# A change to a kernel

A Trainium2 kernel in raw Bass. Each change is traced through the code before it is run; then its result is given, and at the end why.

## The inputs

From the reference program:

~~~python
D_MODEL = 1024
BATCH = 1
SEQ = 256
DEPTH = 1
CHUNK = 64
Q_BLOCK = 128
N_MEM = 256
EPS = 1e-6
SB_HD = 128
SB_HEADS = D_MODEL // SB_HD
SB_W = SB_HEADS * SB_HD
ML_HEADS = 4
ML_HD = D_MODEL // ML_HEADS
ML_W = ML_HEADS * ML_HD
X_HEADS = 4
X_HD = D_MODEL // X_HEADS
X_W = X_HEADS * X_HD
CONV_W = 4
D_FF = 4 * D_MODEL
N_BRANCH = 3
IN_SIZES = (SB_W, SB_W, SB_W, ML_W, ML_W, ML_W, ML_W, ML_HEADS, ML_HEADS, X_W, N_BRANCH * D_MODEL)
IN_SPLITS = tuple(int(v) for v in np.cumsum(IN_SIZES)[:-1])
N_IN = int(sum(IN_SIZES))
HEAD_DIM = 64
N_ATT_HEADS = 12
ATT_WIDTH = N_ATT_HEADS * HEAD_DIM
DILATED_PATTERNS = ((128, 1), (512, 4), (2048, 16))
ATT_BLOCK = 128
SSM_EXPAND = 2
SSM_INNER = SSM_EXPAND * D_MODEL
SSM_HEAD_DIM = 64
SSM_HEADS = SSM_INNER // SSM_HEAD_DIM
SSM_GROUPS = 8
SSM_STATE = 128
SSM_CONV = 4
SSM_CHUNK = 128
CONV_DIM = SSM_INNER + 2 * SSM_GROUPS * SSM_STATE
FFN_HIDDEN = 4 * D_MODEL
N_BRANCHES = 2
IN_PROJ_WIDTH = sum(IN_SPLITS_2)
def setup_inputs(seed=0):
    out = dict(first_inputs(seed))
    for name, value in second_inputs(seed + 1).items():
        if name != "x":
            out[name + "_2"] = value
    return out
def setup_inputs(seed=0):
    import zlib
    import numpy as np
    out = dict(_drawn_inputs(seed))
    spreads = {}
    factors = {'g_mix': 3.634,
     'b_gate': 8.0,
     'conv_b': 64.0,
     'ml_norm_g': 40.872,
     'g_mem': 8.0,
     'q_norm_g': 8.0,
     'k_norm_g': 8.0,
     'g_mlp': 8.453,
     'b_gate_2': 200.0,
     'conv_b_2': 200.0,
     'norm_mix_pre_w_2': 8.0,
     'dt_bias_2': 3.97,
     'd_skip_2': 64.0,
     'ssm_norm_w_2': 64.0,
     'norm_mix_post_w_2': 64.0,
     'norm_ffn_pre_w_2': 64.0,
     'norm_ffn_post_w_2': 64.0,
     'a_log_2': 3.349}
    for name, (base, spread) in spreads.items():
        noise = np.random.default_rng([zlib.crc32(name.encode()), seed]).standard_normal(out[name].shape)
        drawn = base * np.exp(spread * noise) if base else spread * noise
        out[name] = jnp.asarray(drawn.astype(out[name].dtype))
    for name, factor in factors.items():
        out[name] = (out[name] * factor).astype(out[name].dtype)
    return out
~~~

## The kernel

This version passes the check below. Parts that the changes do not touch are left out, as marked.

~~~python
import concourse.bass as bass
from concourse import mybir
from contextlib import ExitStack
FP32 = mybir.dt.float32
FP32R = mybir.dt.float32r
ALU = mybir.AluOpType
ACT = mybir.ActivationFunctionType
AXX = mybir.AxisListType.X
P = 128
T = 256
D = 1024
KT = D // P
CW = 256
EPS = 1e-6
SLOTS = 3
STAGES = (("cross", 12), ("stick", 12), ("mlstm", 16), ("gx", 8), ("gs", 8), ("gm", 8), ("out", 4), ("up", 16),
          ("down", 16), ("att", 9), ("ssm", 24), ("ga", 8), ("gq", 12), ("out2", 4), ("up2", 16), ("down2", 16))
def unit_tables():
    base, filled = {}, []
    for name, n in STAGES:
        base[name] = len(filled)
        filled += [not (name.startswith("down") or name in ("gx", "gs", "gm", "ga", "gq")) for k in range(n)]
    before = [sum(filled[v] for v in range(u % SLOTS, u, SLOTS)) for u in range(len(filled))]
    return base, filled, before
BASE, FILLED, BANKED = unit_tables()
SBQ, SBK, SBV, MLQ, MLK, MLV, MLO, MLI = (n * D for n in range(8))
XQ = MLI + 8
GATE = XQ + D
AQ, AK, AV = 0, 768, 1536
SZ = 2304
SX = SZ + 2048
SB_ = SX + 2048
SC = SB_ + 1024
SDT = SC + 1024
GATE2 = SDT + 32
H0, M0, Y0 = 0, 8, 16
H2, M2 = M0, H0
YSB, YML, YX = Y0, Y0 + 8, Y0 + 16
YAT, YSS = Y0, Y0 + 6
U0 = 8
SQ = 4400
OPND = 40
TAB = 40 * KT + 20
PARAM_TILES = (
    (("conv_w_2", 128),),
    (("conv_w", 64), ("conv_b", 16), ("g_mix", 8), ("g_mem", 8), ("g_mlp", 8), ("ml_norm_g", 8),
     ("q_norm_g", 2), ("k_norm_g", 2), ("norm_mix_pre_w_2", 8)),
    (("conv_b_2", 32), ("ssm_norm_w_2", 16), ("norm_mix_post_w_2", 8),
     ("norm_ffn_pre_w_2", 8)),
)
# ... lines 51 to 53 left out
        at = 0
# ... lines 55 to 59 left out
    def __init__(self, eng, sem):
        self.eng, self.sem, self.n = eng, sem, 0
# ... lines 62 to 65 left out
def build(nc, a, out):
    ctx = ExitStack()
    with ctx:
        def sb(name, shape, dt=FP32):
            return ctx.enter_context(nc.sbuf_tensor(name, shape, dt))
        sems = {}
        def S(name):
            if name not in sems:
                sems[name] = ctx.enter_context(nc.semaphore(name))
            return sems[name]
        raw = sb("raw", [P, SLOTS, KT, CW])
        w_hi = sb("w_hi", [P, SLOTS, KT, CW], FP32R)
        w_lo = sb("w_lo", [P, SLOTS, KT, CW], FP32R)
        x_hi = sb("x_hi", [P, OPND, T], FP32R)
        x_lo = sb("x_lo", [P, OPND, T], FP32R)
        res = sb("res", [P, KT, T])
        mix = sb("mix", [P, KT, T])
        cst = sb("cst", [P, 3 * P + 2 * 384])
        ident, ones, later = (cst[:, n * P:(n + 1) * P] for n in range(3))
        strict3 = cst[:, 3 * P:3 * P + 384]
        incl3 = cst[:, 3 * P + 384:]
        pcol = sb("pcol", [P, 3 * P])
# ... lines 88 to 92 left out
        ps = ctx.enter_context(nc.psum_tensor("ps", [P, 8, 512], FP32))
        col = param_columns()
        def cells(at, *dims):
            n = 1
            for d in dims:
                n *= d
            v = arena[:, at:at + n]
            if len(dims) == 2:
                return v.rearrange("p (a b) -> p a b", a=dims[0])
            if len(dims) == 3:
                return v.rearrange("p (a b c) -> p a b c", a=dims[0], b=dims[1])
            return v
        def bank(b, *dims):
            v = ps[:, b, :]
            if len(dims) == 3:
                return v[:, 0:dims[0] * dims[1] * dims[2]].rearrange("p (a b c) -> p a b c", a=dims[0], b=dims[1])
            if len(dims) == 2:
                return v[:, 0:dims[0] * dims[1]].rearrange("p (a b) -> p a b", a=dims[0])
            return v[:, 0:dims[0]]
        def pc(name, k=0):
            return pcol[:, col[name] + k:col[name] + k + 1]
        def rows(t, at, n):
            return t[:, at:at + n, :]
        def need(eng, name, n):
            if n > 0:
                eng.wait_ge(S(name), n)
        eps = small[:, 0:1]
# ... lines 120 to 123 left out
        mem_row, mem_col = small[:, 384:640], small[:, 208:210]
        x_row = cells(7168, T)
# ... lines 126 to 132 left out
        w_in, w_in2 = a["w_in"][0], a["w_in_2"][0]
        def cols_of(w, k0, nk, at, n=CW):
            return w[k0 * P:(k0 + nk) * P, at:at + n].rearrange("(k p) n -> p k n", p=P)
        def halves(w, k0, at, nk=KT):
            h = nk // 2
            return [(cols_of(w, k0 + n, h, at), n, h, 0, CW) for n in (h, 0)]
        def load(eng, u, parts):
            s = u % SLOTS
            need(eng, f"w_split{s}", u // SLOTS)
            for src, k0, nk, c0, nc_ in parts:
                name = f"w_early{u}_{k0}" if u < 2 else f"w_in{s}"
                eng.dma_start(raw[:, s, k0:k0 + nk, c0:c0 + nc_], src).then_inc(S(name), 16)
        def split_hi(act, u):
            s, n = u % SLOTS, u // SLOTS
            act.wait_ge(S(f"w_in{s}"), n * 32 + (32 if s == 2 else 0))
            need(act, f"unit{s}", n)
            nc.scalar.copy(w_hi[:, s], raw[:, s]).then_inc(S(f"w_hi{s}"), 1)
        def split_lo(dve, u):
            s = u % SLOTS
            dve.wait_ge(S(f"w_hi{s}"), u // SLOTS + 1)
            nc.vector.tensor_tensor(w_lo[:, s], raw[:, s], w_hi[:, s].bitcast(FP32), ALU.subtract)\
                .then_inc(S(f"w_split{s}"), 1)
        def finished(eng, u):
            eng.wait_ge(S(f"unit{u % SLOTS}"), u // SLOTS + 1)
        def evacuated(eng, u):
            eng.wait_ge(S(f"bank{u % SLOTS}"), BANKED[u] + 1)
        def taken(u):
            return S(f"bank{u % SLOTS}")
        def unit_bank(u):
            return bank(u % SLOTS, 2, CW)
        def products(pe, u, o, at, tok, nk=KT, out_=None, start=True, stop=True, lo=None, k0=0):
            s = u % SLOTS
            dst = unit_bank(u)[:, o] if out_ is None else out_
            for k in range(k0, nk):
                if lo is not None:
                    name, before, per = lo
                    pe.wait_ge(S(name), before + k // per + 1)
                for m, (wt, xt) in enumerate(((w_hi, x_hi), (w_hi, x_lo), (w_lo, x_hi))):
                    if tok:
                        l, r = xt[:, at + k, o * P:(o + 1) * P], wt[:, s, k, :]
                    else:
                        l, r = wt[:, s, k, o * P:(o + 1) * P], xt[:, at + k, :]
                    last = nc.tensor.matmul(dst, l, r, start=start and k == 0 and m == 0,
                                            stop=stop and k == nk - 1 and m == 2)
            return last
# ... lines 178 to 186 left out
        memt = cells(5120, KT, T)
        c_kq, c_v, c_sq, c_r, c_kqn, c_p, c_pT = (cells(0, 4, T), cells(1024, 2, T), cells(1536, 4, T), cells(2560, 2, T),
                                                  cells(3072, 4, T), cells(4096, 2, T), cells(4608, 2, T))
# ... lines 190 to 197 left out
        def m_vo(j):
            return cells(1032 * (j % 2), 2, 516)
        def m_v(j, t):
            return m_vo(j)[:, t, 0:258]
        def m_o(j):
            return m_vo(j)[:, :, 258:514]
        def vo_banks(j):
            return sorted(U("mlstm", j, n, 4) % SLOTS for n in (2, 3))
        def m_num(t):
            return bank(4 + t, 258)
# ... lines 208 to 257 left out
        def U(stage, i, n=0, per=1):
            return BASE[stage] + per * i + n
        def cross_units(i):
            k, second, third = (U("cross", i, n, 3) for n in range(3))
            return (k, third, second) if i == 0 else (k, second, third)
        block = ctx.enter_context(nc.Block())
        @block.sync
        def _(sp):
            def quarters(dst, src, name):
                for n in (0, 4):
                    sp.dma_start(dst[:, n:n + 4], src[:, n:n + 4]).then_inc(S(f"{name}{n}"), 16)
            def wide_load(u, w, k0, at, nk=4):
                sp.wait_ge(S(f"w_split{u % SLOTS}"), u // SLOTS)
                per = nk // 2
                for k in (0, per):
                    sp.dma_start(wide(raw[:, u % SLOTS])[:, k:k + per], cols_of(w, k0 + k, per, at, 512))\
                        .then_inc(S(f"w_in{u % SLOTS}"), 16)
# ... lines 275 to 277 left out
            def deep(stage, w):
                for i in range(16):
                    load(sp, U(stage, i), halves(w, i % 4 * KT, i // 4 * CW))
            quarters(memt, a["mem_t"], "mem_in")
            for i in range(4):
                k, q, v = cross_units(i)
                mem_k = halves(a["w_mem_kv"][0], 0, i * CW)
                mem_v = halves(a["w_mem_kv"][0], 0, i * CW + D)
                x_q = halves(w_in, 0, i * CW + XQ)
                if i == 0:
                    load(sp, k, mem_k[::-1])
                    load(sp, v, mem_v[::-1])
                    quarters(res[:, :, :], a["x_t"], "x_in")
                    load(sp, q, x_q)
                else:
                    load(sp, k, mem_k)
                    load(sp, q, x_q)
# ... lines 295 to 393 left out
        def _(act):
            ahead = iter(range(len(FILLED)))
            chain = Chain(act, S("act_chain"))
            A = nc.scalar.activation
            def inv_rms(dst, src, n):
                chain(A(dst, src, ACT.Ln, bias=eps, scale=1.0 / n))
                return A(dst, dst, ACT.Exp, scale=-0.5)
            def tables():
                act.preload_act_table_set("natural_log_exp_and_others")
            def evac(u, dst, func=ACT.Copy):
                finished(act, u)
                A(dst, unit_bank(u), func).then_inc(taken(u), 1)
            def split():
                split_hi(act, next(ahead))
            act.dma_start(pcol[:, :], a["params"]).then_inc(S("pcol"), 16)
            tables()
            act.wait_ge(S("pcol"), 16)
            for b in range(4):
                act.wait_ge(S(f"mem_in{b // 2 * 4}"), 16)
                for k in (2 * b, 2 * b + 1):
                    last = A(x_hi[:, M0 + k], memt[:, k], ACT.Identity, scale=pc("g_mem", k))
                last.then_inc(S("mem_hi"), 1)
            act.dma_start(ident, a["consts"][:, 0:P]).then_inc(S("ident"), 16)
            def early_hi(u):
                next(ahead)
                for n in (0, 4):
                    act.wait_ge(S(f"w_early{u}_{n}"), 16)
                    A(w_hi[:, u, n:n + 4], raw[:, u, n:n + 4], ACT.Copy)\
                        .then_inc(S(f"w_hi{u}_half" if n == 0 else f"w_hi{u}"), 1)
            def x_square(b):
                v = slice(2 * b, 2 * b + 2)
                A(mix[:, v], res[:, v], ACT.Square).then_inc(S("x_sq"), 1)
            def x_normed(b):
                act.wait_ge(S("x_n"), b + 1)
                A(rows(x_hi, H0 + 2 * b, 2), mix[:, 2 * b:2 * b + 2], ACT.Copy).then_inc(S("xn_hi"), 1)
            early_hi(0)
            act.wait_ge(S("eps"), 1)
            act.wait_ge(S("mem_ss"), 1)
            inv_rms(mem_row, bank(6, T), D).then_inc(S("mem_rs"), 1)
            early_hi(1)
            for b in range(4):
                act.wait_ge(S(f"x_in{b // 2 * 4}"), 16)
                for k in (2 * b, 2 * b + 1):
                    last = A(x_hi[:, YSB + k], res[:, k], ACT.Identity, scale=pc("g_mix", k))
                last.then_inc(S("x_hi"), 1)
            x_square(0)
            x_square(1)
            split()
            act.dma_start(tab[:, :], a["thin"]).then_inc(S("tab"), 16)
            act.dma_start(cst[:, 2 * P:], a["consts"][:, 2 * P:]).then_inc(S("cst_in"), 16)
            x_square(2)
            x_square(3)
            def cross_v(i):
                u = cross_units(i)[2]
                if i == 0:
                    act.wait_ge(S("mem_col"), 1)
                finished(act, u)
                for t in range(2):
                    last = A(c_v[:, t], unit_bank(u)[:, t], ACT.Identity, scale=mem_col[:, t:t + 1])
                last.then_inc(taken(u), 1)
            def cross_square_k(i):
                evacuated(act, cross_units(i)[0])
                A(c_sq[:, 0:2], c_kq[:, 0:2], ACT.Square).then_inc(S("c_sq"), 1)
            cross_square_k(0)
            split()
            act.wait_ge(S("x_ss"), 1)
            inv_rms(x_row, bank(7, T), D).then_inc(S("x_rs"), 1)
            cross_v(0)
            split()
            def gate_logs():
                act.wait_ge(S("thin_b"), 1)
                chain(A(g_lf, g_zf, ACT.Abs))
                chain(A(g_lf, g_lf, ACT.Exp, scale=-1.0))
                A(g_lf, g_lf, ACT.Ln, bias=1.0).then_inc(S("thin_sp"), 1)
            def cross(i, j):
                evacuated(act, cross_units(j)[1])
                A(c_sq[:, 2:4], c_kq[:, 2:4], ACT.Square).then_inc(S("c_sq"), 1)
                split()
                act.wait_ge(S("c_ss"), j + 1)
                inv_rms(c_r, bank(3, 2, T), T).then_inc(S("c_r"), 1)
                split()
                if i == 4:
                    gate_logs()
                act.wait_ge(S("soft_mx"), j + 1)
                for t in range(2):
                    last = A(c_p[:, t], bank(4, 2, T)[:, t], ACT.Exp, bias=cx[:, t:t + 1], scale=1.0 / 16,
                             accum_out=cx[:, 2 + t:3 + t])
                last.then_inc(S("soft_p"), 1)
                if i < 4:
                    cross_square_k(i)
                split()
                if i == 1:
                    for b in range(4):
                        x_normed(b)
                act.wait_ge(S("soft_y"), j + 1)
                A(rows(x_hi, 2 * j + YX, 2), bank(6, 2, T), ACT.Copy).then_inc(S("y_hi"), 1)
                if i < 4:
                    cross_v(i)
                else:
                    evac(U("cross", i, 2, 3), s_v)
                    A(x_hi[:, M0 + 3], cst[:, P:3 * P], ACT.Copy).then_inc(S("sums_r"), 1)
            for i in range(1, 5):
                cross(i, i - 1)
            def stick_logs(j):
                act.wait_ge(S("s_z"), j + 1)
                A(s_e, ps[:, 3:5, 0:384], ACT.Abs, scale=P ** -0.5).then_inc(S("s_abs"), 1)
                act.wait_ge(S("s_abs"), j + 1)
                chain(A(s_e, s_e, ACT.Exp, scale=-1.0))
                A(s_p, s_e, ACT.Ln, bias=1.0).then_inc(S("s_sp"), 1)
# ... lines 503 to 522 left out
                    last = A(dst[:, n], pad[:, n, 0:T], ACT.Identity, bias=pc("conv_b" + name, tiles[n]),
                             scale=pc("conv_w" + name, tiles[n]))
# ... lines 525 to 662 left out
            def deep(dst, done0, stop, g=None):
                for b in range(16):
                    if b < stop:
                        split()
                    if b % 4 == 3:
                        act.wait_ge(S(f"deep{b // 4 % 2}"), b // 8 + done0 + 2)
                        if g is not None:
                            high(dst, g, b // 4, H0, "b_hi")
                        squares(dst, b // 4 * 2)
# ... lines 672 to 836 left out
        def _(dve):
            ahead = iter(range(len(FILLED)))
            chain = Chain(dve, S("dve_chain"))
            V = nc.vector
            tt, ts, stt = V.tensor_tensor, V.tensor_scalar, V.scalar_tensor_tensor
            def split():
                split_lo(dve, next(ahead))
            def evac(u, dst):
                finished(dve, u)
                V.tensor_copy(dst, unit_bank(u)).then_inc(taken(u), 1)
            def bc(v, n, at=1):
                v = v.unsqueeze(at)
                return v.broadcast_to([*v.shape[:at], n, *v.shape[at + 1:]])
            def low(at, src, hi_name, n, lo_name, k=2):
                dve.wait_ge(S(hi_name), n)
                tt(rows(x_lo, at, k), src, rows(x_hi, at, k).bitcast(FP32), ALU.subtract).then_inc(S(lo_name), 1)
            for n, name in enumerate(("p_used", "q_proj", "deep0", "deep1")):
                V.memset(small[:, 200 + n:201 + n], 0.0).then_inc(S(name), 1)
            def mem_pair(b):
                dve.wait_ge(S("mem_sq"), b + 1)
                v = cells(2048, KT, T)
                tt(v[:, 2 * b], v[:, 2 * b], v[:, 2 * b + 1], ALU.add).then_inc(S("mem_pair"), 1)
            for b in range(4):
                v = slice(2 * b, 2 * b + 2)
                dve.wait_ge(S(f"mem_in{b // 2 * 4}"), 16)
                tt(cells(2048, KT, T)[:, v], memt[:, v], memt[:, v], ALU.mult).then_inc(S("mem_sq"), 1)
                if b:
                    mem_pair(b - 1)
            mem_pair(3)
            dve.wait_ge(S("pcol"), 16)
            for b in range(4):
                dve.wait_ge(S("mem_hi"), b + 1)
                for k in (2 * b, 2 * b + 1):
                    last = stt(x_lo[:, M0 + k], memt[:, k], pc("g_mem", k), x_hi[:, M0 + k].bitcast(FP32),
                               ALU.mult, ALU.subtract)
                last.then_inc(S("mem_lo"), 1)
            def early_lo(u):
                next(ahead)
                for n in (0, 4):
                    dve.wait_ge(S(f"w_hi{u}_half" if n == 0 else f"w_hi{u}"), 1)
                    tt(w_lo[:, u, n:n + 4], raw[:, u, n:n + 4], w_hi[:, u, n:n + 4].bitcast(FP32), ALU.subtract)\
                        .then_inc(S(f"w_lo{u}_half" if n == 0 else f"w_split{u}"), 1)
            early_lo(0)
            early_lo(1)
            for b in range(4):
                dve.wait_ge(S("x_hi"), b + 1)
                for k in (2 * b, 2 * b + 1):
                    last = stt(x_lo[:, YSB + k], res[:, k], pc("g_mix", k), x_hi[:, YSB + k].bitcast(FP32),
                               ALU.mult, ALU.subtract)
                last.then_inc(S("x_lo"), 1)
            def x_pair(b):
                dve.wait_ge(S("x_sq"), b + 1)
                tt(mix[:, 2 * b], mix[:, 2 * b], mix[:, 2 * b + 1], ALU.add).then_inc(S("x_pair"), 1)
            def x_normed(b):
                for k in (2 * b, 2 * b + 1):
                    last = stt(mix[:, k], res[:, k], pc("g_mix", k), x_row, ALU.mult, ALU.mult)
                last.then_inc(S("x_n"), 1)
            def cross_q(i):
                u = cross_units(i)[1]
                finished(dve, u)
                tt(c_kq[:, 2:4], unit_bank(u), bc(x_row, 2), ALU.mult).then_inc(taken(u), 1)
            def cross_k(i):
                u = cross_units(i)[0]
                if i == 0:
                    dve.wait_ge(S("mem_rs"), 1)
                finished(dve, u)
                if i == 0:
                    tt(c_kq[:, 0], unit_bank(u)[:, 0], mem_row, ALU.mult)
                    tt(c_kq[:, 1], bank(3, T), mem_row, ALU.mult).then_inc(taken(u), 1)
                else:
                    tt(c_kq[:, 0:2], unit_bank(u), bc(mem_row, 2), ALU.mult).then_inc(taken(u), 1)
            cross_k(0)
            dve.wait_ge(S("mem_ct"), 1)
            V.tensor_copy(mem_col, bank(5, 2, P)[:, :, 0:1].rearrange("p a b -> p (a b)")).then_inc(S("mem_col"), 1)
            x_pair(0)
            x_pair(1)
            split()
            x_pair(2)
            x_pair(3)
            split()
            dve.wait_ge(S("x_rs"), 1)
            cross_q(0)
            dve.wait_ge(S("tab"), 16)
            def gate_inputs():
                dve.wait_ge(S("thin_z"), 1)
                ts(g_zi, bank(7, T)[0:4], b_i, None, ALU.add)
                chain(ts(g_zf, bank(7, T)[32:36], b_f, None, ALU.add))
                tt(g_zi, g_zi, bank(7, T)[64:68], ALU.add)
                tt(g_zf, g_zf, bank(7, T)[96:100], ALU.add).then_inc(S("thin_b"), 1)
                dve.wait_ge(S("thin_b"), 1)
            def gate_rows():
# ... lines 928 to 935 left out
            def cross_pair(j, n):
                dve.wait_ge(S("c_sq"), 2 * j + n + 1)
                tt(c_sq[:, 2 * n], c_sq[:, 2 * n], c_sq[:, 2 * n + 1], ALU.add).then_inc(S("c_pair"), 1)
            cross_pair(0, 0)
            def cross(i, j):
                cross_pair(j, 1)
                if i == 1:
                    split()
                split()
                dve.wait_ge(S("c_r"), j + 1)
                for n in range(4):
                    g = pc(("k_norm_g", "q_norm_g")[n // 2], n % 2)
                    last = stt(c_kqn[:, n], c_kq[:, n], g, c_r[:, n // 2], ALU.mult, ALU.mult)
                last.then_inc(S("c_n"), 1)
                dve.wait_ge(S("c_n"), j + 1)
                if i < 4:
                    cross_k(i)
                else:
                    evac(U("cross", i, 0, 3), c_kq[:, 0:2])
                    gate_inputs()
                split()
                dve.wait_ge(S("soft_lg"), j + 1)
                chain(V.tensor_reduce(cx[:, 4:6], bank(4, 2, T), AXX, ALU.max, negate=True))
                ts(cx[:, 0:2], cx[:, 4:6], 1.0 / 16, None, ALU.mult).then_inc(S("soft_mx"), 1)
                if i == 4:
                    gate_rows()
                dve.wait_ge(S("soft_p"), j + 1)
                chain(V.reciprocal(cx[:, 6:8], cx[:, 2:4]))
                for t in range(2):
                    last = ts(c_p[:, t], c_p[:, t], cx[:, 6 + t:7 + t], None, ALU.mult)
                last.then_inc(S("soft_pn"), 1)
                for b in range(4):
                    if i == 1:
                        x_normed(b)
                    if i == 2:
                        low(H0 + 2 * b, mix[:, 2 * b:2 * b + 2], "xn_hi", b + 1, "xn_lo")
                dve.wait_ge(S("soft_t"), j + 1)
                V.tensor_copy(c_pT, bank(5, 2, T)).then_inc(S("soft_pt"), 1)
                if i < 4:
                    cross_q(i)
                else:
                    evac(U("cross", i, 1, 3), c_kq[:, 2:4])
                if i < 4:
                    cross_pair(i, 0)
                split()
                low(2 * j + YX, bank(6, 2, T), "y_hi", j + 1, "y_lo")
                if i == 4:
                    dve.wait_ge(S("thin_ct"), 1)
                    V.tensor_copy(acol, bank(7, 4, 4)[:, 0:2])
                    V.tensor_copy(m_em, bank(7, 4, 4)[:, 2:4]).then_inc(S("thin_col"), 1)
# ... lines 986 to 1024 left out
                        last = stt(dst[:, n], pad[:, n, m:m + T], pc("conv_w" + name, tiles[n] + stride * m),
                                   dst[:, n], ALU.mult, ALU.add)
# ... lines 1027 to 1193 left out
            def deep(stage, dst, add, n, stop, g=None):
                for b in range(16):
                    if b < stop:
                        split()
                    if b % 4 == 3:
                        c = b // 4
                        finished(dve, U(stage, b))
                        d, v = rows(dst, 2 * c, 2), ps[:, 3 + c % 2 * 2:5 + c % 2 * 2, 0:T]
                        last = tt(d, d, v, ALU.add) if add else V.tensor_copy(d, v)
                        last.then_inc(S(f"deep{c % 2}"), 1)
                        if g is not None:
                            lower(dst, g, c, 0, H0, ("b_hi", "b_lo"))
                        pair(n, c)
# ... lines 1207 to 1426 left out
        def _(pe):
            FP, TOK = False, True
            def mm(o, l, r, start=True, stop=True):
                return nc.tensor.matmul(o, l, r, start=start, stop=stop)
            def tr(o, i):
                return nc.tensor.transpose(o, i, ident[0:i.shape[0], 0:i.shape[0]])
# ... lines 1433 to 1435 left out
            def half(u, o, at, tok=FP, nk=KT, lo=None):
                if o == 0:
                    begin(u)
                last = products(pe, u, o, at, tok, nk, lo=lo)
                if o == 1:
                    last.then_inc(S(f"unit{u % SLOTS}"), 1)
# ... lines 1442 to 1447 left out
                    for o, dst in enumerate((unit_bank(u)[:, 0], bank(5, T))):
                        last = products(pe, u, o, at, FP, nk, out_=dst, stop=nk == KT, lo=lo, k0=k0)
                last.then_inc(S(f"unit{u % SLOTS}"), 1)
            def early(u, o, at, tok, kind, hi, lo):
                dst = bank(3, T) if u == 0 and o else unit_bank(u)[:, o]
                cols = slice(o * P, (o + 1) * P)
                wt, xt = ((w_hi, x_hi), (w_hi, x_lo), (w_lo, x_hi))[kind]
                for k in range(KT):
                    if kind == 1:
                        pe.wait_ge(S(lo), k // 2 + 1)
                    else:
                        name = ("w_hi", None, "w_lo")[kind]
                        if kind == 0:
                            pe.wait_ge(S(hi), k // 2 + 1)
                            pe.wait_ge(S(f"w_hi{u}_half" if k < 4 and u < 2 else f"w_hi{u}"), 1)
                        else:
                            pe.wait_ge(S(f"w_lo{u}_half" if k < 4 and u < 2 else f"w_split{u}"), 1)
                    if tok:
                        l, r = xt[:, at + k, cols], wt[:, u, k, :]
                    else:
                        l, r = wt[:, u, k, cols], xt[:, at + k, :]
                    last = nc.tensor.matmul(dst, l, r, start=kind == 0 and k == 0, stop=kind == 2 and k == KT - 1)
                return last
            pe.wait_ge(S("ones"), 1)
            for _ in range(14):
                mm(bank(4, P), ones, ones)
            for b in range(4):
                pe.wait_ge(S("mem_pair"), b + 1)
                last = mm(bank(6, T), ones, cells(2048, KT, T)[:, 2 * b], b == 0, b == 3)
            last.then_inc(S("mem_ss"), 1)
            k, q, v = cross_units(0)
            for kind in range(3):
                for o in range(2):
                    last = early(k, o, M0, FP, kind, "mem_hi", "mem_lo")
            last.then_inc(S(f"unit{k}"), 1)
            for kind in range(3):
                early(v, 0, M0, TOK, kind, "mem_hi", "mem_lo")
            pe.wait_ge(S("ident"), 16)
            pe.wait_ge(S("mem_rs"), 1)
            for t in range(2):
                last = tr(bank(5, 2, P)[:, t], mem_row[:, t * P:(t + 1) * P])
            last.then_inc(S("mem_ct"), 1)
            for kind in range(3):
                last = early(v, 1, M0, TOK, kind, "mem_hi", "mem_lo")
            last.then_inc(S(f"unit{v}"), 1)
            for kind in range(3):
                early(q, 0, YSB, FP, kind, "x_hi", "x_lo")
            for b in range(4):
                pe.wait_ge(S("x_pair"), b + 1)
                last = mm(bank(7, T), ones, mix[:, 2 * b], b == 0, b == 3)
            last.then_inc(S("x_ss"), 1)
            for kind in range(3):
                last = early(q, 1, YSB, FP, kind, "x_hi", "x_lo")
            last.then_inc(S(f"unit{q}"), 1)
            def gate_sums():
                pe.wait_ge(S("tab"), 16)
                pe.wait_ge(S("x_n"), 4)
                thin_products(((0, 4), (32, 4)), lambda k: thin[:, k], mix).then_inc(S("thin_z"), 1)
            def gate_columns():
                pe.wait_ge(S("thin_rows"), 1)
# ... lines 1508 to 1511 left out
            def cross_sums(j):
                pe.wait_ge(S("c_pair"), 2 * j + 2)
                for n in range(2):
                    last = mm(bank(3, 2, T)[:, n], ones, c_sq[:, 2 * n])
                last.then_inc(S("c_ss"), 1)
            def cross_logits(j):
                pe.wait_ge(S("c_n"), j + 1)
                for t in range(2):
                    for d in range(2):
                        last = mm(bank(4, 2, T)[:, t], c_kqn[:, 2 + d, t * P:(t + 1) * P], c_kqn[:, d], d == 0, d == 1)
                last.then_inc(S("soft_lg"), 1)
# ... lines 1523 to 1532 left out
                    for m in range(2):
                        last = mm(bank(6, 2, T)[:, d], c_v[:, m, d * P:(d + 1) * P], c_pT[:, m], m == 0, m == 1)
                last.then_inc(S("soft_y"), 1)
            pe.wait_ge(S("cst_in"), 16)
            for i in range(1, 5):
                k, q, v = (U("cross", i, n, 3) for n in range(3))
                mem, x = (M0, YSB) if i < 4 else (H0, H0)
                if i == 4:
                    pe.wait_ge(S("xn_lo"), 4)
                half(k, 0, mem)
                cross_sums(i - 1)
                if i == 4:
                    gate_sums()
                half(k, 1, mem)
                half(q, 0, x)
                cross_logits(i - 1)
                half(q, 1, x)
# ... lines 1550 to 1712 left out
            def deep(stage, done0):
                for b in range(16):
                    u, c = U(stage, b), b // 4
                    begin(u)
                    pe.wait_ge(S("f_lo"), 8 * done0 + 4 * (b % 4 + 1))
                    if b % 4 == 0:
                        pe.wait_ge(S(f"deep{c % 2}"), c // 2 + done0 + 1)
                    for o in range(2):
                        last = products(pe, u, o, U0 + KT * (b % 4), FP, out_=bank(3 + c % 2 * 2 + o, T),
                                        start=b % 4 == 0, stop=b % 4 == 3)
                    last.then_inc(S(f"unit{u % SLOTS}"), 1)
# ... lines 1724 to 1954 left out
INPUTS = ("x", "mem", "g_mix", "w_in", "b_if", "b_gate", "conv_w", "conv_b", "ml_norm_g", "g_mem", "w_mem_kv",
# ... lines 1956 to 1973 left out
PACKED = tuple(name for tile in PARAM_TILES for name, _ in tile)
def layouts(given):
    import numpy as np
    def turned(v):
        return np.ascontiguousarray(v[0].T.reshape(KT, P, T).transpose(1, 0, 2))
    params = np.zeros((3 * P, P), np.float32)
    for name, at in param_columns().items():
# ... lines 1981 to 1994 left out
def kernel(**inputs):
# ... lines 1996 to 2004 left out
    for name, v in given.items():
        if name not in ("x", "mem", "b_if", "dt_bias_2", "a_log_2", "d_skip_2") + PACKED:
            arrays[f"in_{name}"] = v
            a[name] = nc.dram_tensor(f"in_{name}", v.shape, mybir.dt.from_np(v.dtype), kind="ExternalInput").ap()
    a["rows"] = nc.dram_tensor("rows", (3, 32, T), FP32, kind="Internal").ap()
    out = nc.dram_tensor("out_0_dram", (1, T, D), FP32, kind="ExternalOutput").ap()
# ... lines 2011 to 2014 left out
~~~

## The check

Each version is built for the chip and then run in the instruction-level simulator with its race detector on. The run must end, and the outputs must be finite and agree with the reference within bounds. A version can fail by a data race, a semaphore race, a deadlock, NaN or inf, wrong values, a read of memory that it has not written, or a refusal by the build. The simulator fills memory that was never written with NaN and refuses most reads of bytes that still belong to an earlier tile. The race detector takes semaphore waits and drains, with what follows from them, as order. Queue order serves between TensorE's matmuls and transposes, except in the row-tile case below; on another engine it does not order a compute instruction's write after an earlier compute instruction's read, whatever the distance. It also counts as data races, when nothing orders them, two engines on one PSUM bank and 32-partition quadrant, reads included; two matmuls from different row tiles of one tiling mode into one bank and quadrant; and two Pool instructions in which different Q7 cores both read or both write the same 16 partitions, the cores being counted from each operand's start partition. A wait on an engine's compute instruction covers its earlier compute instructions. Most reads of SBUF or PSUM bytes last written under another tensor's name are refused, padding included.

## Change 1, to the kernel above

~~~diff
--- before.py
+++ after.py
@@ -42,9 +42,9 @@
 OPND = 40
 TAB = 40 * KT + 20
 PARAM_TILES = (
+    (("g_mix", 8), ("g_mem", 8), ("conv_w", 64), ("conv_b", 16), ("g_mlp", 8), ("ml_norm_g", 8),
+     ("q_norm_g", 2), ("k_norm_g", 2), ("norm_mix_pre_w_2", 8)),
     (("conv_w_2", 128),),
-    (("conv_w", 64), ("conv_b", 16), ("g_mix", 8), ("g_mem", 8), ("g_mlp", 8), ("ml_norm_g", 8),
-     ("q_norm_g", 2), ("k_norm_g", 2), ("norm_mix_pre_w_2", 8)),
     (("conv_b_2", 32), ("ssm_norm_w_2", 16), ("norm_mix_post_w_2", 8),
      ("norm_ffn_pre_w_2", 8)),
 )
@@ -140,11 +140,11 @@
             s = u % SLOTS
             need(eng, f"w_split{s}", u // SLOTS)
             for src, k0, nk, c0, nc_ in parts:
-                name = f"w_early{u}_{k0}" if u < 2 else f"w_in{s}"
+                name = f"w_early{u}_{k0}" if u < SLOTS else f"w_in{s}"
                 eng.dma_start(raw[:, s, k0:k0 + nk, c0:c0 + nc_], src).then_inc(S(name), 16)
         def split_hi(act, u):
             s, n = u % SLOTS, u // SLOTS
-            act.wait_ge(S(f"w_in{s}"), n * 32 + (32 if s == 2 else 0))
+            act.wait_ge(S(f"w_in{s}"), n * 32)
             need(act, f"unit{s}", n)
             nc.scalar.copy(w_hi[:, s], raw[:, s]).then_inc(S(f"w_hi{s}"), 1)
         def split_lo(dve, u):
@@ -263,9 +263,6 @@
         block = ctx.enter_context(nc.Block())
         @block.sync
         def _(sp):
-            def quarters(dst, src, name):
-                for n in (0, 4):
-                    sp.dma_start(dst[:, n:n + 4], src[:, n:n + 4]).then_inc(S(f"{name}{n}"), 16)
             def wide_load(u, w, k0, at, nk=4):
                 sp.wait_ge(S(f"w_split{u % SLOTS}"), u // SLOTS)
                 per = nk // 2
@@ -278,17 +275,22 @@
             def deep(stage, w):
                 for i in range(16):
                     load(sp, U(stage, i), halves(w, i % 4 * KT, i // 4 * CW))
-            quarters(memt, a["mem_t"], "mem_in")
+            def in_half(dst, src, name, n):
+                sp.dma_start(dst[:, n:n + 4], src[:, n:n + 4]).then_inc(S(f"{name}{n}"), 16)
             for i in range(4):
                 k, q, v = cross_units(i)
                 mem_k = halves(a["w_mem_kv"][0], 0, i * CW)
                 mem_v = halves(a["w_mem_kv"][0], 0, i * CW + D)
                 x_q = halves(w_in, 0, i * CW + XQ)
                 if i == 0:
-                    load(sp, k, mem_k[::-1])
+                    in_half(memt, a["mem_t"], "mem_in", 0)
+                    load(sp, k, mem_k[1:])
+                    in_half(memt, a["mem_t"], "mem_in", 4)
+                    load(sp, k, mem_k[:1])
                     load(sp, v, mem_v[::-1])
-                    quarters(res[:, :, :], a["x_t"], "x_in")
-                    load(sp, q, x_q)
+                    in_half(res, a["x_t"], "x_in", 0)
+                    in_half(res, a["x_t"], "x_in", 4)
+                    load(sp, q, x_q[::-1])
                 else:
                     load(sp, k, mem_k)
                     load(sp, q, x_q)
@@ -405,42 +407,56 @@
                 A(dst, unit_bank(u), func).then_inc(taken(u), 1)
             def split():
                 split_hi(act, next(ahead))
-            act.dma_start(pcol[:, :], a["params"]).then_inc(S("pcol"), 16)
+            act.dma_start(pcol[:, 0:16], a["params"][:, 0:16]).then_inc(S("pcol"), 16)
             tables()
             act.wait_ge(S("pcol"), 16)
-            for b in range(4):
+            def mem_high(b):
                 act.wait_ge(S(f"mem_in{b // 2 * 4}"), 16)
                 for k in (2 * b, 2 * b + 1):
                     last = A(x_hi[:, M0 + k], memt[:, k], ACT.Identity, scale=pc("g_mem", k))
-                last.then_inc(S("mem_hi"), 1)
-            act.dma_start(ident, a["consts"][:, 0:P]).then_inc(S("ident"), 16)
-            def early_hi(u):
-                next(ahead)
-                for n in (0, 4):
-                    act.wait_ge(S(f"w_early{u}_{n}"), 16)
-                    A(w_hi[:, u, n:n + 4], raw[:, u, n:n + 4], ACT.Copy)\
-                        .then_inc(S(f"w_hi{u}_half" if n == 0 else f"w_hi{u}"), 1)
+                last.then_inc(S("in_hi"), 1)
+            def mem_square(b):
+                v = slice(2 * b, 2 * b + 2)
+                A(cells(2048, KT, T)[:, v], memt[:, v], ACT.Square).then_inc(S("in_sq"), 1)
+            def early_half(u, n):
+                act.wait_ge(S(f"w_early{u}_{n}"), 16)
+                A(w_hi[:, u, n:n + 4], raw[:, u, n:n + 4], ACT.Copy)\
+                    .then_inc(S("w_hi_half" if n == 0 else f"w_hi{u}"), 1)
             def x_square(b):
                 v = slice(2 * b, 2 * b + 2)
-                A(mix[:, v], res[:, v], ACT.Square).then_inc(S("x_sq"), 1)
+                A(mix[:, v], res[:, v], ACT.Square).then_inc(S("in_sq"), 1)
             def x_normed(b):
                 act.wait_ge(S("x_n"), b + 1)
                 A(rows(x_hi, H0 + 2 * b, 2), mix[:, 2 * b:2 * b + 2], ACT.Copy).then_inc(S("xn_hi"), 1)
-            early_hi(0)
-            act.wait_ge(S("eps"), 1)
-            act.wait_ge(S("mem_ss"), 1)
-            inv_rms(mem_row, bank(6, T), D).then_inc(S("mem_rs"), 1)
-            early_hi(1)
+            for u in range(SLOTS):
+                next(ahead)
+            mem_high(0)
+            early_half(0, 0)
+            mem_square(0)
+            mem_high(2)
+            early_half(0, 4)
+            mem_square(1)
+            act.dma_start(ident, a["consts"][:, 0:P]).then_inc(S("ident"), 16)
+            early_half(1, 0)
+            mem_square(2)
+            early_half(1, 4)
+            mem_square(3)
             for b in range(4):
                 act.wait_ge(S(f"x_in{b // 2 * 4}"), 16)
                 for k in (2 * b, 2 * b + 1):
                     last = A(x_hi[:, YSB + k], res[:, k], ACT.Identity, scale=pc("g_mix", k))
-                last.then_inc(S("x_hi"), 1)
+                last.then_inc(S("in_hi"), 1)
+            act.dma_start(pcol[:, 16:], a["params"][:, 16:]).then_inc(S("pcol_rest"), 16)
+            early_half(2, 0)
+            early_half(2, 4)
+            act.wait_ge(S("eps"), 1)
+            act.wait_ge(S("in_ss"), 1)
+            inv_rms(mem_row, bank(6, T), D).then_inc(S("in_rs"), 1)
             x_square(0)
-            x_square(1)
-            split()
             act.dma_start(tab[:, :], a["thin"]).then_inc(S("tab"), 16)
             act.dma_start(cst[:, 2 * P:], a["consts"][:, 2 * P:]).then_inc(S("cst_in"), 16)
+            split()
+            x_square(1)
             x_square(2)
             x_square(3)
             def cross_v(i):
@@ -456,10 +472,9 @@
                 A(c_sq[:, 0:2], c_kq[:, 0:2], ACT.Square).then_inc(S("c_sq"), 1)
             cross_square_k(0)
             split()
-            act.wait_ge(S("x_ss"), 1)
-            inv_rms(x_row, bank(7, T), D).then_inc(S("x_rs"), 1)
+            act.wait_ge(S("in_ss"), 2)
+            inv_rms(x_row, bank(7, T), D).then_inc(S("in_rs"), 1)
             cross_v(0)
-            split()
             def gate_logs():
                 act.wait_ge(S("thin_b"), 1)
                 chain(A(g_lf, g_zf, ACT.Abs))
@@ -491,7 +506,9 @@
                     cross_v(i)
                 else:
                     evac(U("cross", i, 2, 3), s_v)
+                    act.wait_ge(S("cst_in"), 16)
                     A(x_hi[:, M0 + 3], cst[:, P:3 * P], ACT.Copy).then_inc(S("sums_r"), 1)
+            act.wait_ge(S("pcol_rest"), 16)
             for i in range(1, 5):
                 cross(i, i - 1)
             def stick_logs(j):
@@ -852,41 +869,57 @@
                 tt(rows(x_lo, at, k), src, rows(x_hi, at, k).bitcast(FP32), ALU.subtract).then_inc(S(lo_name), 1)
             for n, name in enumerate(("p_used", "q_proj", "deep0", "deep1")):
                 V.memset(small[:, 200 + n:201 + n], 0.0).then_inc(S(name), 1)
+            def fold(sq, a, b, name):
+                return tt(sq[:, a], sq[:, a], sq[:, b], ALU.add).then_inc(S(name), 1)
             def mem_pair(b):
-                dve.wait_ge(S("mem_sq"), b + 1)
-                v = cells(2048, KT, T)
-                tt(v[:, 2 * b], v[:, 2 * b], v[:, 2 * b + 1], ALU.add).then_inc(S("mem_pair"), 1)
-            for b in range(4):
-                v = slice(2 * b, 2 * b + 2)
+                dve.wait_ge(S("in_sq"), b + 1)
+                fold(cells(2048, KT, T), 2 * b, 2 * b + 1, "in_pair")
+            def mem_fold(b):
+                dve.wait_ge(S("in_pair"), 3 + b)
+                fold(cells(2048, KT, T), 0, 2 * b, "in_pair")
+            def mem_high(b):
                 dve.wait_ge(S(f"mem_in{b // 2 * 4}"), 16)
-                tt(cells(2048, KT, T)[:, v], memt[:, v], memt[:, v], ALU.mult).then_inc(S("mem_sq"), 1)
-                if b:
-                    mem_pair(b - 1)
-            mem_pair(3)
-            dve.wait_ge(S("pcol"), 16)
-            for b in range(4):
-                dve.wait_ge(S("mem_hi"), b + 1)
+                for k in (2 * b, 2 * b + 1):
+                    last = ts(x_hi[:, M0 + k], memt[:, k], pc("g_mem", k), None, ALU.mult)
+                last.then_inc(S("mem_hi_v"), 1)
+            def mem_low(b):
+                dve.wait_ge(S(("in_hi", "mem_hi_v")[b % 2]), b // 2 + 1)
                 for k in (2 * b, 2 * b + 1):
                     last = stt(x_lo[:, M0 + k], memt[:, k], pc("g_mem", k), x_hi[:, M0 + k].bitcast(FP32),
                                ALU.mult, ALU.subtract)
-                last.then_inc(S("mem_lo"), 1)
-            def early_lo(u):
+                last.then_inc(S("in_lo"), 1)
+            def early_half(u, n):
+                dve.wait_ge(S("w_hi_half" if n == 0 else f"w_hi{u}"), u + 1 if n == 0 else 1)
+                tt(w_lo[:, u, n:n + 4], raw[:, u, n:n + 4], w_hi[:, u, n:n + 4].bitcast(FP32), ALU.subtract)\
+                    .then_inc(S("w_lo_half" if n == 0 else f"w_split{u}"), 1)
+            for u in range(SLOTS):
                 next(ahead)
-                for n in (0, 4):
-                    dve.wait_ge(S(f"w_hi{u}_half" if n == 0 else f"w_hi{u}"), 1)
-                    tt(w_lo[:, u, n:n + 4], raw[:, u, n:n + 4], w_hi[:, u, n:n + 4].bitcast(FP32), ALU.subtract)\
-                        .then_inc(S(f"w_lo{u}_half" if n == 0 else f"w_split{u}"), 1)
-            early_lo(0)
-            early_lo(1)
+            dve.wait_ge(S("pcol"), 16)
+            mem_high(1)
+            mem_low(0)
+            mem_low(1)
+            early_half(0, 0)
+            mem_high(3)
+            mem_low(2)
+            mem_low(3)
+            early_half(0, 4)
+            early_half(1, 0)
+            early_half(1, 4)
             for b in range(4):
-                dve.wait_ge(S("x_hi"), b + 1)
+                mem_pair(b)
+            for b in range(1, 4):
+                mem_fold(b)
+            for b in range(4):
+                dve.wait_ge(S("in_hi"), 2 + b + 1)
                 for k in (2 * b, 2 * b + 1):
                     last = stt(x_lo[:, YSB + k], res[:, k], pc("g_mix", k), x_hi[:, YSB + k].bitcast(FP32),
                                ALU.mult, ALU.subtract)
-                last.then_inc(S("x_lo"), 1)
+                last.then_inc(S("in_lo"), 1)
+            early_half(2, 0)
+            early_half(2, 4)
             def x_pair(b):
-                dve.wait_ge(S("x_sq"), b + 1)
-                tt(mix[:, 2 * b], mix[:, 2 * b], mix[:, 2 * b + 1], ALU.add).then_inc(S("x_pair"), 1)
+                dve.wait_ge(S("in_sq"), 4 + b + 1)
+                tt(mix[:, 2 * b], mix[:, 2 * b], mix[:, 2 * b + 1], ALU.add).then_inc(S("in_pair"), 1)
             def x_normed(b):
                 for k in (2 * b, 2 * b + 1):
                     last = stt(mix[:, k], res[:, k], pc("g_mix", k), x_row, ALU.mult, ALU.mult)
@@ -894,11 +927,15 @@
             def cross_q(i):
                 u = cross_units(i)[1]
                 finished(dve, u)
-                tt(c_kq[:, 2:4], unit_bank(u), bc(x_row, 2), ALU.mult).then_inc(taken(u), 1)
+                if i == 0:
+                    tt(c_kq[:, 2], unit_bank(u)[:, 0], x_row, ALU.mult)
+                    tt(c_kq[:, 3], bank(4, T), x_row, ALU.mult).then_inc(taken(u), 1)
+                else:
+                    tt(c_kq[:, 2:4], unit_bank(u), bc(x_row, 2), ALU.mult).then_inc(taken(u), 1)
             def cross_k(i):
                 u = cross_units(i)[0]
                 if i == 0:
-                    dve.wait_ge(S("mem_rs"), 1)
+                    dve.wait_ge(S("in_rs"), 1)
                 finished(dve, u)
                 if i == 0:
                     tt(c_kq[:, 0], unit_bank(u)[:, 0], mem_row, ALU.mult)
@@ -908,15 +945,18 @@
             cross_k(0)
             dve.wait_ge(S("mem_ct"), 1)
             V.tensor_copy(mem_col, bank(5, 2, P)[:, :, 0:1].rearrange("p a b -> p (a b)")).then_inc(S("mem_col"), 1)
-            x_pair(0)
-            x_pair(1)
-            split()
-            x_pair(2)
-            x_pair(3)
-            split()
-            dve.wait_ge(S("x_rs"), 1)
+            split()
+            for b in range(4):
+                x_pair(b)
+            dve.wait_ge(S("in_pair"), 7 + 4)
+            for b in (0, 4):
+                fold(mix, b, b + 2, "in_pair")
+            split()
+            dve.wait_ge(S("in_rs"), 2)
             cross_q(0)
             dve.wait_ge(S("tab"), 16)
+            dve.wait_ge(S("pcol_rest"), 16)
+            dve.wait_ge(S("cst_in"), 16)
             def gate_inputs():
                 dve.wait_ge(S("thin_z"), 1)
                 ts(g_zi, bank(7, T)[0:4], b_i, None, ALU.add)
@@ -939,8 +979,6 @@
             cross_pair(0, 0)
             def cross(i, j):
                 cross_pair(j, 1)
-                if i == 1:
-                    split()
                 split()
                 dve.wait_ge(S("c_r"), j + 1)
                 for n in range(4):
@@ -1448,57 +1486,69 @@
                     for o, dst in enumerate((unit_bank(u)[:, 0], bank(5, T))):
                         last = products(pe, u, o, at, FP, nk, out_=dst, stop=nk == KT, lo=lo, k0=k0)
                 last.then_inc(S(f"unit{u % SLOTS}"), 1)
-            def early(u, o, at, tok, kind, hi, lo):
-                dst = bank(3, T) if u == 0 and o else unit_bank(u)[:, o]
+            def early(u, o, at, tok, kind, hi, lo, ks=range(KT)):
+                dst = bank({0: 3, 2: 4}[u], T) if u != 1 and o else unit_bank(u)[:, o]
                 cols = slice(o * P, (o + 1) * P)
                 wt, xt = ((w_hi, x_hi), (w_hi, x_lo), (w_lo, x_hi))[kind]
-                for k in range(KT):
+                for k in ks:
                     if kind == 1:
-                        pe.wait_ge(S(lo), k // 2 + 1)
+                        pe.wait_ge(S("in_lo"), lo + k // 2 + 1)
                     else:
                         name = ("w_hi", None, "w_lo")[kind]
                         if kind == 0:
-                            pe.wait_ge(S(hi), k // 2 + 1)
-                            pe.wait_ge(S(f"w_hi{u}_half" if k < 4 and u < 2 else f"w_hi{u}"), 1)
+                            hi(k // 2)
+                            pe.wait_ge(S("w_hi_half" if k < 4 else f"w_hi{u}"), u + 1 if k < 4 else 1)
                         else:
-                            pe.wait_ge(S(f"w_lo{u}_half" if k < 4 and u < 2 else f"w_split{u}"), 1)
+                            pe.wait_ge(S("w_lo_half" if k < 4 else f"w_split{u}"), u + 1 if k < 4 else 1)
                     if tok:
                         l, r = xt[:, at + k, cols], wt[:, u, k, :]
                     else:
                         l, r = wt[:, u, k, cols], xt[:, at + k, :]
                     last = nc.tensor.matmul(dst, l, r, start=kind == 0 and k == 0, stop=kind == 2 and k == KT - 1)
                 return last
+            def mem_high(b):
+                pe.wait_ge(S(("in_hi", "mem_hi_v")[b % 2]), b // 2 + 1)
+            def x_high(b):
+                pe.wait_ge(S("in_hi"), 2 + b + 1)
             pe.wait_ge(S("ones"), 1)
             for _ in range(14):
-                mm(bank(4, P), ones, ones)
-            for b in range(4):
-                pe.wait_ge(S("mem_pair"), b + 1)
-                last = mm(bank(6, T), ones, cells(2048, KT, T)[:, 2 * b], b == 0, b == 3)
-            last.then_inc(S("mem_ss"), 1)
+                mm(bank(7, P), ones, ones)
             k, q, v = cross_units(0)
+            for h in (0, 4):
+                for kind in range(3):
+                    for o in range(2):
+                        last = early(k, o, M0, FP, kind, mem_high, 0, range(h, h + 4))
+            last.then_inc(S(f"unit{k}"), 1)
+            for o in range(2):
+                for kind in range(3):
+                    last = early(v, o, M0, TOK, kind, mem_high, 0)
+            last.then_inc(S(f"unit{v}"), 1)
+            pe.wait_ge(S("in_pair"), 7)
+            mm(bank(6, T), ones, cells(2048, KT, T)[:, 0]).then_inc(S("in_ss"), 1)
             for kind in range(3):
                 for o in range(2):
-                    last = early(k, o, M0, FP, kind, "mem_hi", "mem_lo")
-            last.then_inc(S(f"unit{k}"), 1)
-            for kind in range(3):
-                early(v, 0, M0, TOK, kind, "mem_hi", "mem_lo")
-            pe.wait_ge(S("ident"), 16)
-            pe.wait_ge(S("mem_rs"), 1)
-            for t in range(2):
-                last = tr(bank(5, 2, P)[:, t], mem_row[:, t * P:(t + 1) * P])
-            last.then_inc(S("mem_ct"), 1)
-            for kind in range(3):
-                last = early(v, 1, M0, TOK, kind, "mem_hi", "mem_lo")
-            last.then_inc(S(f"unit{v}"), 1)
-            for kind in range(3):
-                early(q, 0, YSB, FP, kind, "x_hi", "x_lo")
-            for b in range(4):
-                pe.wait_ge(S("x_pair"), b + 1)
-                last = mm(bank(7, T), ones, mix[:, 2 * b], b == 0, b == 3)
-            last.then_inc(S("x_ss"), 1)
-            for kind in range(3):
-                last = early(q, 1, YSB, FP, kind, "x_hi", "x_lo")
+                    last = early(q, o, YSB, FP, kind, x_high, 4)
+                if kind == 1:
+                    pe.wait_ge(S("ident"), 16)
+                    pe.wait_ge(S("in_rs"), 1)
+                    for t in range(2):
+                        turn = tr(bank(5, 2, P)[:, t], mem_row[:, t * P:(t + 1) * P])
+                    turn.then_inc(S("mem_ct"), 1)
             last.then_inc(S(f"unit{q}"), 1)
+            def x_sums():
+                pe.wait_ge(S("in_pair"), 7 + 6)
+                mm(bank(7, T), ones, mix[:, 0], True, False)
+                mm(bank(7, T), ones, mix[:, 4], False, True).then_inc(S("in_ss"), 1)
+            def by_kinds(u, o, at):
+                if o == 0:
+                    need(pe, f"bank{u % SLOTS}", BANKED[u])
+                for kind, (wt, xt) in enumerate(((w_hi, x_hi), (w_hi, x_lo), (w_lo, x_hi))):
+                    name = ("w_hi", "w_hi", "w_split")[kind]
+                    pe.wait_ge(S(f"{name}{u % SLOTS}"), u // SLOTS + 1)
+                    for k in range(KT):
+                        last = nc.tensor.matmul(unit_bank(u)[:, o], wt[:, u % SLOTS, k, o * P:(o + 1) * P], xt[:, at + k, :],
+                                                start=kind == 0 and k == 0, stop=kind == 2 and k == KT - 1)
+                return last
             def gate_sums():
                 pe.wait_ge(S("tab"), 16)
                 pe.wait_ge(S("x_n"), 4)
@@ -1533,17 +1583,22 @@
                     for m in range(2):
                         last = mm(bank(6, 2, T)[:, d], c_v[:, m, d * P:(d + 1) * P], c_pT[:, m], m == 0, m == 1)
                 last.then_inc(S("soft_y"), 1)
-            pe.wait_ge(S("cst_in"), 16)
             for i in range(1, 5):
                 k, q, v = (U("cross", i, n, 3) for n in range(3))
                 mem, x = (M0, YSB) if i < 4 else (H0, H0)
                 if i == 4:
                     pe.wait_ge(S("xn_lo"), 4)
-                half(k, 0, mem)
-                cross_sums(i - 1)
-                if i == 4:
-                    gate_sums()
-                half(k, 1, mem)
+                if i == 1:
+                    by_kinds(k, 0, mem)
+                    x_sums()
+                    by_kinds(k, 1, mem).then_inc(S(f"unit{k % SLOTS}"), 1)
+                    cross_sums(0)
+                else:
+                    half(k, 0, mem)
+                    cross_sums(i - 1)
+                    if i == 4:
+                        gate_sums()
+                    half(k, 1, mem)
                 half(q, 0, x)
                 cross_logits(i - 1)
                 half(q, 1, x)
~~~

### Trace

1. The hunks in order.
- `PARAM_TILES`: the tile holding `g_mix`, `g_mem` moves first.
- `load`/`split_hi`: unit 2 also loads on `w_early2_*`; the `w_in2` offset goes.
- Sync: `in_half` interleaves the halves of `memt`, unit 0, unit 1, `res`, unit 2.
- ACT: `pcol` arrives in two DMAs; half the `g_mem` products go to DVE; ACT takes the memory squares; three early units; merged semaphores `in_hi`, `in_sq`, `in_rs`, `w_hi_half`.
- ACT/DVE: new waits on `pcol_rest` and `cst_in`; one later split is removed on each.
- DVE: `fold`, `mem_high`, `mem_low`, `early_half`; `cross_q(0)` reads banks 2 and 4.
- PE: `early` with `ks`, warm-up in bank 7, q in banks 2 and 4, `x_sums`, `by_kinds`; the `cst_in` wait is removed.

2. Parameter columns. The first tile totals 8+8+64+16+8+8+2+2+8 = 124, within 128. `g_mix` is columns 0–7 and `g_mem` 8–15, so `pcol[:, 0:16]` covers both. The destination `pcol[:, :]` was `[P, 384]`, `a["params"]` has that shape too, and the slice is legal. ACT and DVE wait on `pcol` before using these columns. Other columns are read in `cross` (`k_norm_g`); DVE waits `pcol_rest` ahead of `cross_pair(0, 0)`, ACT ahead of `cross(1, 0)`. Pool's use of `pcol`, if any, is left out.

3. Loads. `halves` gives k0=4 then k0=0, so `mem_k[1:]` signals `w_early0_0` and `mem_k[:1]` signals `w_early0_4`. Each semaphore gets one DMA of 16. For u=3, n=1, `split_hi` waits `w_in0 >= 32`; for u=5 `w_in2 >= 32`, since unit 2 no longer counts there. Load of u=3 waits `w_split0 >= 1`, incremented by DVE after both halves and after DVE waited on `w_hi0`, so ACT's reads of `raw` are done too. Closed.

4. Is the split iterator still aligned? Before, ACT had early 0, 1 and three splits 2, 3, 4 ahead of `cross(1, 0)`. Now three `next(ahead)` and two splits, units 3 and 4. DVE formerly reached 2, 3, and 4 inside `cross(1)`; now 3 and 4 come before `in_rs >= 2`, and `cross(1)` starts at unit 5 on both engines. Aligned.

5. Merged counters. `in_hi` (ACT only): memory blocks 0 and 2 give 1, 2; x blocks give 3–6. PE `mem_high(0)`, `(2)` wait 1, 2; odd blocks wait `mem_hi_v` 1, 2; `x_high(b)` waits 3+b. `in_lo` (DVE only): 1–4 memory, 5–8 x; PE waits `lo + k//2 + 1` with lo 0 or 4. `in_sq` (ACT): 1–4, then 5–8. `w_hi_half` and `w_lo_half` reach u+1 in unit order. `in_ss` is 1 then 2 on PE; `in_rs` 1 then 2 on ACT. Each has one producing engine, so no wait is met by a foreign increment.

6. `in_pair`: four `mem_pair` give 4. `mem_fold(1)` waits 4, giving 5; `(2)` waits 5; `(3)` waits 6, giving 7. So each read of cell 0 follows its last write by a wait. PE waits 7 and reads cell 0 only, which then holds all eight squares. `x_pair` gives 11; DVE waits 11, folds 0+=2 and 4+=6, giving 13. PE waits 13 and adds mix 0 and 4, which covers every pair.

7. Do the arena bytes collide? The squares are 2048–4096; `c_sq[:, 2:4]` is 2048–2560, `c_r` 2560–3072, `c_kqn` 3072–4096. ACT writes `c_sq[:, 2:4]` after waiting `in_ss`, which follows PE's wait on `in_pair` 7, hence all folds and PE's read. DVE's `c_kqn` write follows `in_rs`, the same chain. `x_normed` overwrites `mix` after `in_rs >= 2`, which covers PE's reads and all DVE folds.

8. `mem_high` on DVE: `ts(x_hi..., memt, pc, None, ALU.mult)`, one SBUF input with a `[P,1]` fp32 scalar and an output in the fp32r tensor; DVE already writes `x_lo` and `w_lo` in that dtype. `mem_low(1)` and `(3)` wait `mem_hi_v` before reading back. Whatever rounding the high part gets, the low part is taken from it. Legal.

9. PSUM. Unit 0 writes banks 0 and 3, starting only at k=0 kind 0 in the first half and stopping at k=7 kind 2; the two outputs have separate banks, so neither start clears the other. Unit 1 finishes output 0 before output 1 starts in bank 1, and the skill says a first matmul clears bits, not data. Unit 2 interleaves outputs in banks 2 and 4, again separate. The transposes go to bank 5 in between.
Bank reuse: `cross_logits(0)` writes bank 4 after `c_n >= 1`, which DVE signals after `cross_q(0)`. `cross_sums(0)` writes bank 3 after `c_pair >= 2`, later than `cross_k(0)` on DVE. Bank 7 takes only PE writes until ACT reads after `in_ss >= 2`. `by_kinds(3, 0)` waits `bank0 >= 1`, since `BANKED[3]` is 1.

10. Deadlock? PE: k, v, then `in_pair` 7. DVE's folds need `in_sq` 4 and `w_hi1`, issued by ACT before any PE-dependent wait. ACT then converts x and unit 2 before waiting `in_ss` 1; it signals `in_rs` 1. PE's q needs `in_hi` 6, `in_lo` 8, unit 2 halves, and `in_rs` 1 at the transposes: all available. DVE's `mem_ct` wait, after `cross_k(0)`, follows PE's transposes.
Next, unit 3: ACT splits after `x_square(0)` with `unit0 >= 1`; DVE splits after `mem_col`. PE `by_kinds(3, 0)` waits `w_hi0 >= 2`, `w_split0 >= 2`, both reached. `x_sums` waits 13: DVE gets there after unit 3's split, needing ACT squares 8, which come before ACT's `in_ss >= 2`. ACT's unit 4 split also precedes that wait, so DVE's unit 4 split passes. Then `in_rs` 2, `cross_q(0)`, `bank2`, `c_sq` 2, `c_pair` 2, `cross_sums(0)`, `c_ss`. ACT's unit 5 split needs `unit2 >= 1`, already given. No cycle appears.

11. Removed PE wait on `cst_in`. Could PE read `later` or the masks before arrival? DVE waits `cst_in` before `cross_pair(0, 0)`, and PE's `cross_sums(0)` waits `c_pair >= 2`, so PE is ordered transitively. ACT waits `cst_in` before copying `cst[:, P:3 * P]`; the ones half is covered by PE's `ones` wait through `in_ss`.

12. `cross_q(0)`: one `finished(dve, 2)` covers both banks, and `taken(2)` sits on the second instruction, covering the first. `x_row` is ready by `in_rs >= 2`. Each instruction has one PSUM tensor input, within the skill's limit of one.

13. No fault is found in the printed lines. The riskiest new access is the in-place folding of squares read by PE, closed by `dve.wait_ge(S("in_pair"), 3 + b)` and `pe.wait_ge(S("in_pair"), 7)`. The remaining risk is an unseen reader of late `pcol` columns. The forecast is a pass.

Verdict before the run: it passes the check (chance of passing: 88 in 100).

### Result

The version passed the check. It also gave the right result on a Trainium2 chip.

## Why change 1 passed

A near version deadlocked:

~~~text
DeadlockException: Deadlock detected!
simulate(): machine quiescent with 24 timeline(s) still parked — deadlock:
  core 0 I-2220: parked on SemWait { wait: SyncWait { sync_type: semaphore, id: 225, ant_name: Some("in_pair"), wait_mode: sem_ge_imm, wait_value: Some(4), wait_reg: None }, receive_overhead_ns: 7 }
  core 0 I-4205: parked on SemWait { wait: SyncWait { sync_type: semaphore, id: 225, ant_name: Some("in_pair"), wait_mode: sem_ge_imm, wait_value: Some(7), wait_reg: None }, receive_overhead_ns: 29 }
[cut]
~~~

From that version to this one:

~~~diff
--- before.py
+++ after.py
@@ -874,8 +874,8 @@
             def mem_pair(b):
                 dve.wait_ge(S("in_sq"), b + 1)
-                fold(cells(2048, KT, T), 2 * b, 2 * b + 1, "mem_pair")
+                fold(cells(2048, KT, T), 2 * b, 2 * b + 1, "in_pair")
             def mem_fold(b):
                 dve.wait_ge(S("in_pair"), 3 + b)
-                fold(cells(2048, KT, T), 0, 2 * b, "mem_pair")
+                fold(cells(2048, KT, T), 0, 2 * b, "in_pair")
             def mem_high(b):
                 dve.wait_ge(S(f"mem_in{b // 2 * 4}"), 16)
@@ -951,5 +951,5 @@
             dve.wait_ge(S("in_pair"), 7 + 4)
             for b in (0, 4):
-                fold(mix, b, b + 2, "x_pair")
+                fold(mix, b, b + 2, "in_pair")
             split()
             dve.wait_ge(S("in_rs"), 2)
~~~

The place most easily broken is the merged counter `in_pair`, because the folds that raise it also wait on it. All its increments come from DVE through `fold` or `x_pair`: four from `mem_pair`, so `dve.wait_ge(S("in_pair"), 3 + b)` with b = 1 finds 4; three from `mem_fold`, giving the 7 that PE waits for; four from `x_pair`, giving the 11 of `7 + 4`; and two folds of `mix`, giving the 13 of `7 + 6`. The lines that keep this right are the three `fold` calls that pass `"in_pair"`, the first of them `fold(cells(2048, KT, T), 2 * b, 2 * b + 1, "in_pair")`.

In the near version that first call and the `mem_fold` call passed `"mem_pair"`. Nothing then raised `in_pair` before the first `mem_fold`, and DVE issues `x_pair` only later. The message shows both results: I-2220 parked on `in_pair` at 4, the value of `mem_fold(1)`, and I-4205 parked at 7, the value PE awaits before `mm(bank(6, T), ones, ...)`. The `"x_pair"` name in the `mix` folds would have left `in_pair` short of 13 for `x_sums`; the run stopped before that (not run on its own). The rule is from the code: a wait is met only by increments of the semaphore it names.

The trace in hindsight. The forecast was right. Step 6 decided it: its counts 4, 5, 6, 7, 11 and 13 recount correctly, and they are the counts the near version failed to reach. Step 5's counters and step 10's order of waits also hold against the printed lines. Step 1 is right that "one later split is removed on each": DVE loses `if i == 1: split()`, and ACT loses the `split()` after `cross_v(0)`; DVE's two remaining `split()` calls are only moved, and the count of units in step 4 is right. Step 13's doubt about unseen readers of late `pcol` columns is settled for the simulator by the pass; the chip's right result is a separate observation. Step 3's claim on `raw` holds through `w_hi0`.

To carry over. When several semaphores are merged into one counter, list every increment with the name it passes and recount each wait's threshold in issue order, above all where the incrementing engine waits on that counter itself.
